# A change to a kernel

A Trainium2 kernel in Tile. Each change is traced through the code before it is run; then its result is given, and at the end why.

## The inputs

From the reference program:

~~~python
D_MODEL = 1024
BATCH = 1
SEQ = 128
DEPTH = 2
DEC_BATCH = 1
DEC_SEQ = 512
PAST_LEN = 128
GRID_W = 64
EPS = 1e-6
CHUNK = 64
SHORT_CONV = 3
N_EVEN = (DEPTH + 1) // 2
N_ODD = DEPTH // 2
HY_W = D_MODEL // 2
HY_ORDER = 2
HY_EMB = 33
HY_BANDS = (HY_EMB - 1) // 2
HY_FILTER_HIDDEN = 64
HY_TARGET = 1e-2
HY_FAST = 0.3
HY_SLOW = 1.5
M_HEADS = 4
M_DH = (D_MODEL // 2) // M_HEADS
M_W = M_HEADS * M_DH
EV_CONV = 3 * HY_W + 2 * M_W
EV_PROJ = EV_CONV + 2 * M_W + 4 * M_HEADS
EV_OUT_IN = HY_W + M_W
SSD_INNER = 2 * D_MODEL
SSD_HEADDIM = 64
SSD_HEADS = SSD_INNER // SSD_HEADDIM
SSD_GROUPS = 8
SSD_HPG = SSD_HEADS // SSD_GROUPS
SSD_STATE = 128
SSD_CONV_DIM = SSD_INNER + 2 * SSD_GROUPS * SSD_STATE
OD_PROJ = SSD_INNER + SSD_CONV_DIM + 2 * SSD_HEADS
FFN_HIDDEN = -(-8 * D_MODEL // (3 * 256)) * 256
kernel_name = "hybrid_hyena_mlstm_ssd_prefix_diffusion_step"
~~~

The reference program's inputs, by name, type and shape:

~~~text
x_prompt: float32 [1, 128, 1024]
x_sample: float32 [1, 512, 1024]
state_mlstm_C: float32 [1, 1, 2, 4, 128, 128]
state_mlstm_n: float32 [1, 1, 2, 4, 128]
state_mlstm_m: float32 [1, 1, 2, 4]
state_ssd: float32 [1, 1, 2, 32, 64, 128]
c: float32 [1, 1024]
c_ctx: float32 [1024]
mod_w: float32 [2, 1024, 6144]
mod_b: float32 [2, 6144]
norm1_g: float32 [2, 1024]
norm2_g: float32 [2, 1024]
ffn_w1: float32 [2, 1024, 2816]
ffn_w3: float32 [2, 1024, 2816]
ffn_w2: float32 [2, 2816, 1024]
final_g: float32 [1024]
ev_in_w: float32 [1, 1024, 3600]
ev_conv_w: float32 [1, 3, 2560]
ev_conv_b: float32 [1, 2560]
hy_w1: float32 [1, 33, 64]
hy_b1: float32 [1, 64]
hy_w2: float32 [1, 64, 64]
hy_b2: float32 [1, 64]
hy_w3: float32 [1, 64, 2048]
hy_freq: float32 [1, 64]
hy_bias: float32 [1, 2, 512]
m_gate_b: float32 [1, 16]
m_norm_g: float32 [1, 512]
ev_out_w: float32 [1, 1024, 1024]
od_in_w: float32 [1, 1024, 6208]
od_conv_w: float32 [1, 3, 4096]
od_conv_b: float32 [1, 4096]
ssd_dt_bias: float32 [1, 2, 32]
ssd_A_log: float32 [1, 2, 32]
ssd_D: float32 [1, 32]
ssd_norm_g: float32 [1, 2048]
od_out_w: float32 [1, 2048, 1024]
~~~

## The kernel

This version passes the check below. Parts that the changes do not touch are left out, as marked.

~~~python
import numpy as np
import concourse.bass as bass
import concourse.tile as tile
from concourse import mybir
F32 = mybir.dt.float32
F32R = mybir.dt.float32r
BF16 = mybir.dt.bfloat16
AF = mybir.ActivationFunctionType
ALU = mybir.AluOpType
T = 640
NC = 128
TA = 384
SEGS = ((0, 128), (128, 384), (384, 640))
GRP = ((0, 384), (384, 640))
CLS = ((0, 128, 0), (128, 640, 1))
LAG = 3
HT = 1
HS = "f00 f01 h2 x e2 i00 i01 f10 f11 e3 i10 e3 i11"
HM = (0, 1, 2)
WT = ("wraw", "whi", "wlo", "wraw", "whi", "wlo", "wraw")
RA = (0, 1, 2, 3)
LM = 7
START = 'sssmmrmmmrmmmmmrgsssmmmmmmmmmmr'
G0 = 4
AV = (True, True)
KT = 2
MB = 2
WB = 5
TP = (2, 4, 6)
# ... lines 30 to 36 stand in the diff
PS = dict(mm=4, aux=3, md=1)
PM = dict(mm=3, aux=5)
HB = 10
NE = 2
MD = 0
DL = 3
PD = "md"
PI = "md"
# ... lines 45 to 51 stand in the diff
    return w.reshape(k, 128, m, 128).transpose(2, 0, 1, 3)
def units(tiles):
    t = tiles.reshape(-1, 8, 128, 128)
    return np.ascontiguousarray(t.transpose(0, 2, 1, 3))
def quads(tiles):
    m, k = tiles.shape[0] // 2, tiles.shape[1] // 2
    t = tiles.reshape(m, 2, k, 2, 128, 128).transpose(0, 3, 4, 1, 2, 5)
    return np.ascontiguousarray(t).reshape(m, 2, 128, 256 * k)
def cols(v):
    return np.ascontiguousarray(v.reshape(-1, 128).T)
def layout(P):
    P = {k: np.asarray(v) for k, v in P.items()}
    A = {}
    x = np.concatenate([P["x_prompt"][0], P["x_sample"][0]], 0)
# ... lines 66 to 77 left out
    w13, w2, w2q = [], [], []
    for l in range(2):
        a = np.stack([weight_tiles(P["ffn_w1"][l]), weight_tiles(P["ffn_w3"][l])], 1)
        w13.append(a.reshape(22, 2, 2, 4, 128, 128).transpose(0, 2, 4, 1, 3, 5).reshape(22, 2, 128, 1024))
# ... lines 82 to 84 left out
    A["w13"] = np.ascontiguousarray(np.stack(w13))
# ... lines 86 to 89 left out
def parts(x64):
# ... lines 91 to 93 left out
    hi = b.astype(np.uint32).view(np.float32).reshape(x.shape)
    return hi, (x64 - hi).astype(np.float32)
# ... lines 96 to 115 left out
def hy_feats(L, idx):
# ... lines 117 to 122 left out
    return feats[idx].T, t[idx]
EV_ORDER = list(range(12))
def even_layout(P, A, ng, modb):
# ... lines 126 to 128 left out
    wg = np.zeros((1024, 128), np.float32)
    gb = np.zeros((128, 1), np.float32)
    for q, c in enumerate((0, 8, 4, 12)):
        wg[:, 32 * q:32 * q + 4] = w[:, 3584 + c:3588 + c]
        gb[32 * q:32 * q + 4, 0] = P["m_gate_b"][0][c:c + 4]
    A["evw"] = units(np.concatenate([weight_tiles(wg), wt[16:20], wt[12:16], wo, wt[EV_ORDER]], 0))
# ... lines 135 to 150 left out
    A["hya"] = np.concatenate([P["hy_w1"][0]] + [a for a, _ in fl + fc], 1)
    tc = np.concatenate([b.reshape(-1, 128) for _, b in fl + fc], 0)
# ... lines 153 to 188 left out
def odd_layout(P, A):
# ... lines 190 to 212 left out
    ind = np.zeros((128, 2, 2, 128), np.float32)
    for p in range(128):
        b, d, role, h = p // 32, p // 16 % 2, p // 4 % 4, p % 4
        dm[p, h] = 1
        for s in range(2):
            row = 64 * (role % 2) + 32 * d + 4 * (4 * s + b) + h
            if role < 2:
                selq[row, s, d, p] = 1
            else:
                selv[row, s, p] = 1
        if role < 2:
            onv[p] = 1
        else:
            onq[p, d] = 1
            ind[p, d, h // 2, 64 * (h % 2):64 * (h % 2) + 64] = 1
    A.update(selq=selq, selv=selv, onq=onq, onv=onv, dmask=dm, ind=ind)
class Kern:
    def __init__(self, tc, I, O, dbg=None):
        self.tc, self.nc, self.I, self.O, self.dbg = tc, tc.nc, I, O, dbg
    def dump(self, name, tile_ap, idx=None):
        if self.dbg is not None and name in self.dbg:
            o = self.O[name]
            self.nc.gpsimd.dma_start(o if idx is None else o[idx], tile_ap)
    def build(self):
        tc = self.tc
        with tc.tile_pool(name="const", bufs=1) as cp, \
             tc.tile_pool(name="w", bufs=1) as wp, \
             tc.tile_pool(name="hbuf", bufs=1) as hp, \
             tc.tile_pool(name="tmp", bufs=1) as tp, \
             tc.tile_pool(name="dram", bufs=1, space=bass.MemoryType.DRAM) as dp:
            self.cp, self.wp, self.hp, self.tp, self.dp = cp, wp, hp, tp, dp
            self.modA, self.bg, self.rp, self.flip, self.mid = {}, [], None, True, False
            self.even()
            rp = tc.tile_pool(name="root", bufs=1, side="right", reuse_waits="tile")
            self.rp = rp.__enter__()
            with self.psum("f", mm=3, aux=3, md=2):
                self.ffn(0, lambda d: self.ev_out(1, [d], "ab"))
                self.odd()
                rp.__exit__(None, None, None)
                self.xp.__exit__(None, None, None)
# ... lines 253 to 255 left out
    class PsumPhase:
        def __init__(self, k, name):
            self.k, self.pool = k, k.tc.tile_pool(name="ps" + name, bufs=1, space=bass.MemoryType.PSUM,
                                                  reuse_waits="tile")
# ... lines 260 to 263 left out
    def tick(self, n=1):
        for _ in range(n):
# ... lines 266 to 274 left out
    def even(self):
        nc, tc, I = self.nc, self.tc, self.I
# ... lines 277 to 279 left out
        with tc.tile_pool(name="mat", **right) as matp:
            with tc.tile_pool(name="qkv", **right) as vp:
                with self.psum("s", **PS), tc.tile_pool(name="filt", **right) as fp:
                    a, b, sq = self.consts(vp)
                    self.nq = vp
                    m = self.mod_0([(self.wp, t, 3 if t == "wraw" else 2) for t in WT] +
                                   [(fp, "kb", 6)] * 6 + [(fp, "modr", MB)] * 2 + [(fp, "kb", 6)])
                    gens = dict(m=m, s=self.sines(fp, a, b), r=self.norm_0(sq))
# ... lines 288 to 296 left out
                    self.filter_loads(fp, self.mu[:, 0:1])
                    self.load_mats(matp, self.hL[LM].bitcast(F32)[:, 0:1])
                    f = self.filter(fp, h2)
                    for _ in f:
                        pass
                    self.bg.append(self.mod(0, (2, 3, 4, 5), fp, self.mu[:, 0:1]))
# ... lines 303 to 308 left out
                with self.psum("m", **PM), tc.tile_pool(name="ml", **right) as mp:
# ... lines 310 to 313 left out
            with self.psum("h", fw=4, iv=3, md=1), tc.tile_pool(name="hy", **right) as yp:
# ... lines 315 to 322 left out
                for i, step in enumerate(HS.split()):
                    if i == MD:
                        self.bg.append(self.mod(1, HM, self.wp))
# ... lines 326 to 328 left out
                    elif step[0] == "x":
                        self.yH, self.yL = [], []
                        self.y_tiles(range(4, 8))
                        for h in range(4):
                            self.split(self.k4[:, h], self.yH[h], self.yL[h])
# ... lines 334 to 347 left out
                for d in range(4):
                    for s, e, q in ((0, 128, 0), (128, 640, 1)):
                        z = self.z[d][:, s + q:e + q]
                        self.split(z, self.yH[4 + d][:, s:e], self.yL[4 + d][:, s:e])
    def y_tiles(self, ds):
        for d in ds:
            self.yH.append(self.hb("H", d))
            self.yL.append(self.hb("L", d))
# ... lines 356 to 370 left out
    def conv_pads(self, p, n=2):
        nc = self.nc
        self.U, self.nconv = [], 0
        for i in range(n):
            u = p.tile([128, 643], F32, name=f"U{i}")
            nc.gpsimd.memset(u[:, 0:130:129], 0.0)
            nc.gpsimd.memset(u[:, 642:643], 0.0)
            self.U.append(u)
    def load_mats(self, p, after=None):
        nc, I = self.nc, self.I
        if after is not None:
# ... lines 382 to 389 left out
    def load_inv(self, p, m, after=None):
        nc, I = self.nc, self.I
        if after is not None:
# ... lines 393 to 401 left out
    def split(self, src, h, lo, eng=None):
        self.nc.scalar.activation(h, src, AF.Copy)
        (eng or self.nc.vector).tensor_tensor(lo, src, h.bitcast(F32), op=ALU.subtract)
    def sine(self, a, b, ps, fr, fb):
# ... lines 406 to 409 left out
        nc.vector.tensor_scalar(b, b, magic, None, op0=ALU.subtract)
# ... lines 411 to 416 left out
    def filter_loads(self, p, after):
# ... lines 418 to 423 left out
        for i in range(4):
# ... lines 425 to 429 left out
            nc.vector.tensor_tensor(w[64:128, cs], r[64:128], w[64:128, cs].bitcast(F32), op=ALU.subtract)
        self.fl["hyw3"] = w
    def sines(self, p, a, b):
# ... lines 433 to 439 left out
        for i, (u, v) in enumerate(uv):
# ... lines 441 to 444 left out
        for i, (u, v) in enumerate(uv):
# ... lines 446 to 454 left out
            nc.vector.tensor_tensor(h2l[:, cs], u, h2[0:64, cs].bitcast(F32), op=ALU.subtract)
            self.h2 = h2, h2l
            yield
    def filter(self, p, h2):
# ... lines 459 to 462 left out
        tt, pool, add, sub = nc.vector.tensor_tensor, nc.gpsimd.tensor_tensor, ALU.add, ALU.subtract
        fl = lambda v: v.rearrange("p a b -> p (a b)")
        for o, half in [(o, h) for o in range(2) for h in range(2)]:
            acc = self.t(p, (128, 2, 256), "kacc", 1)
            parts_ = []
            for ut in range(2):
# ... lines 469 to 472 left out
                pool(f[:, 1], d[:, 0], d[:, 1], op=sub)
                pool(f[:, 2], s[:, 0], s[:, 1], op=sub)
# ... lines 475 to 477 left out
                self.split(fl(f), fl(H), fl(L))
# ... lines 479 to 498 left out
            for q, v in enumerate((s, d)):
# ... lines 500 to 502 left out
            self.split(fl(f), fl(H), fl(L))
# ... lines 504 to 514 left out
    def windowed(self, p, h2, o, half, c0, tcol, acc, first):
# ... lines 516 to 518 left out
        for j in range(2):
# ... lines 520 to 531 left out
            if first and j == 0:
# ... lines 533 to 539 left out
        nc.vector.tensor_tensor(fl(kw[1]), fl(kw[0]), fl(kw[1]), op=ALU.subtract)
# ... lines 541 to 554 left out
    def conv(self, p, y, w, raw=None):
        nc = self.nc
        U = self.U[self.nconv % len(self.U)]
        self.nconv += 1
        src = ((1, 0, p[0][:, 0:128]), (130, 128, p[0][:, 128:384]), (386, 384, p[1][:, 0:256]))
        for o, t, q in src:
            n = q.shape[-1]
            if raw is None:
                nc.scalar.activation(U[:, o:o + n], q, AF.Copy)
            else:
                nc.vector.tensor_tensor(U[:, o:o + n], q, self.rb[:, t:t + n], op=ALU.mult)
        if raw is not None:
            b = self.shifts(raw, p)
            for o, e, c in ((1, 129, 0), (130, 642, 1)):
                nc.scalar.activation(U[:, o:e], U[:, o:e], AF.Identity, bias=b[:, c:c + 1])
        nc.scalar.activation(y, U[:, 1:642], AF.Identity, scale=w[:, 1:2], bias=w[:, 3:4])
        nc.vector.scalar_tensor_tensor(y, U[:, 0:641], w[:, 0:1], y, op0=ALU.mult, op1=ALU.add)
        nc.vector.scalar_tensor_tensor(y, U[:, 2:643], w[:, 2:3], y, op0=ALU.mult, op1=ALU.add)
    def hy_forward(self, p, half, o):
# ... lines 574 to 576 left out
        for ci in range(2):
# ... lines 578 to 580 left out
            nc.vector.tensor_tensor(af[:, 256:512], z[:, 129:385], z[:, 640:384:-1], op=ALU.subtract)
            nc.vector.tensor_tensor(af[:, 512:576], z[:, 0:64], z[:, 127:63:-1], op=ALU.add)
            nc.vector.tensor_tensor(af[:, 576:640], z[:, 0:64], z[:, 127:63:-1], op=ALU.subtract)
# ... lines 584 to 591 left out
        self.split(pa, fl(aH), fl(aL))
        self.split(pd, fl(dH), fl(dL))
        self.split(pc[:, 0:256], cH, cL)
        src = {"a": (aH, aL), "d": (dH, dL)}
        Y = {}
        for par in range(2):
            C, S = self.ps("fw"), self.ps("fw")
            for ps, q, (H, L) in ((C, 2 * par, src["ad"[par]]), (S, 2 * par + 1, src["da"[par]])):
                for f in range(2):
                    o_ = ps[:, 256 * f:256 * f + 256]
                    for tt in range(2):
                        mh, ml = (self.fwd[q, s][:, tt, 128 * f:128 * f + 128] for s in range(2))
                        nc.tensor.matmul(o_, mh, H[:, tt], start=tt == 0, stop=False)
                        nc.tensor.matmul(o_, mh, L[:, tt], start=False, stop=False)
                        nc.tensor.matmul(o_, ml, H[:, tt], start=False, stop=tt == 1)
# ... lines 607 to 610 left out
            if half:
                slots = [self.hb(x, 2 * par + i, 512) for i in range(2) for x in "HL"]
# ... lines 613 to 625 left out
        slots = [self.t(p, (128, 256), f"Yc{i}", 2, F32R) for i in range(4)]
# ... lines 627 to 629 left out
    def hy_inverse(self, p, half, o, Y):
        nc = self.nc
        for ci in range(2):
# ... lines 633 to 637 left out
            U, V = self.ps("iv"), self.ps("iv")
            terms = [(U, Y["re", 0], 0), (V, Y["im", 0], 3), (U, Y["im", 1], 1), (V, Y["re", 1], 2)]
            for i, (ps, (H, L), q) in enumerate(terms):
                for f in range(2):
# ... lines 642 to 645 left out
                    if i == f == 0:
                        for x in Y["im", 0]:
                            nc.tensor.matmul(U[:, 0:258], x[:, cs], self.fix, start=False, stop=False)
                    nc.tensor.matmul(ps[:, 0:258], h, ml, start=False, stop=i >= 2 and f == 1)
            Uc = self.ps("iv")
            for q, nm in enumerate(("re", "im")):
# ... lines 652 to 655 left out
            us = self.t(p, (128, 390), "us", 1)
            nc.scalar.activation(us[:, 0:258], U[:, 0:258], AF.Copy, scale=pv)
            nc.scalar.activation(us[:, 258:390], Uc[:, 0:132], AF.Copy, scale=pvc)
            y = self.t(p, (128, 641), "hyy", 1)
            stt, add, sub = nc.vector.scalar_tensor_tensor, ALU.add, ALU.subtract
            nc.gpsimd.memset(y[:, 128:129], 0.0)
            stt(y[:, 129:385], V[:, 1:257], pv, us[:, 1:257], op0=ALU.mult, op1=add)
            stt(y[:, 640:384:-1], V[:, 0:256], pv, us[:, 0:256], op0=ALU.mult, op1=sub)
            nc.gpsimd.tensor_tensor(y[:, 0:64], us[:, 259:323], us[:, 325:389], op=add)
            nc.gpsimd.tensor_tensor(y[:, 127:63:-1], us[:, 258:322], us[:, 324:388], op=sub)
            stt(z[:, 0:385], z[:, 0:385], self.hyb[:, o, ct:ct + 1], y[:, 0:385], op0=ALU.mult, op1=add)
            stt(z[:, 385:641], z[:, 385:641], self.hyb[:, o, ct:ct + 1], y[:, 385:641], op0=ALU.mult, op1=sub)
            nc.gpsimd.tensor_tensor(z, z, gate, op=ALU.mult)
    def spectral(self, p, C, S, kC, kS, n, fix, out):
        nc = self.nc
        tmp = [self.t(p, (128, 512), f"spt{i}", 2) for i in range(4)]
        t1, t2, t3, t4 = (v[:, 0:n] for v in tmp)
        nc.vector.tensor_tensor(t1, C, kC, op=ALU.mult)
        nc.vector.tensor_tensor(t2, S, kS, op=ALU.mult)
        nc.vector.tensor_tensor(t3, C, kS, op=ALU.mult)
        nc.vector.tensor_tensor(t4, S, kC, op=ALU.mult)
        nc.gpsimd.tensor_tensor(t3, t3, t4, op=ALU.add)
        if fix:
            nc.vector.tensor_tensor(t3[0:1, 0:fix], t1[0:1, 0:fix], t2[0:1, 0:fix], op=ALU.add)
        nc.gpsimd.tensor_tensor(t1, t1, t2, op=ALU.subtract)
        self.split(t1, out[0], out[1])
        self.split(t3, out[2], out[3])
    def mlstm_in(self, p, get):
        nc, I = self.nc, self.I
# ... lines 685 to 689 left out
        for g, (s, e) in enumerate(GRP):
# ... lines 691 to 703 left out
        for h in range(4):
            pr = self.block(get, (9 + h) * 8, self.hH, self.hL)
            y = self.t(self.cv, (128, 641), "stage", 2)
            for g, (s, e) in enumerate(GRP):
# ... lines 708 to 711 left out
        nc, I = self.nc, self.I
# ... lines 713 to 741 left out
    def mlstm_gates(self, p, G1):
        nc, I = self.nc, self.I
# ... lines 744 to 754 left out
        stt(LF, G1[64:128], 0.0, l1, op0=ALU.min, op1=ALU.subtract)
        MM = self.t(p, (128, T), "rb")
# ... lines 757 to 768 left out
        nc.vector.tensor_tensor(u, G1[0:64], B, op=ALU.subtract)
        nc.vector.tensor_tensor(MN[64:128], B, M, op=ALU.subtract)
# ... lines 771 to 784 left out
        for d, r, c in ((0, slice(0, 4), 127), (1, slice(32, 36), 0)):
            nc.sync.dma_start(self.O["m"][d], M[r, c:c + 1])
# ... lines 787 to 796 left out
        nc, I = self.nc, self.I
# ... lines 798 to 817 left out
    def mlstm(self, p):
        nc, I = self.nc, self.I
# ... lines 820 to 842 left out
        for i, (d, c) in enumerate(seq):
# ... lines 844 to 860 left out
            else:
                nc.sync.dma_start(self.O["mC"][d], new)
        def out(c, h_):
# ... lines 864 to 867 left out
            nc.vector.tensor_reduce(r[:, 1], sq, axis=mybir.AxisListType.X, op=ALU.add)
# ... lines 869 to 877 left out
        for c in range(5):
# ... lines 879 to 890 left out
            for d in range(2):
# ... lines 892 to 895 left out
                W = self.t(p, (128, 512), "r", NR)
                nc.scalar.activation(W, g, AF.Exp)
                sw = self.t(p, (128, 512), "r", NR)
                stt(sw, S, float(128 ** -0.5), W, op0=ALU.mult, op1=ALU.mult)
                SW.append(sw)
                if c:
# ... lines 902 to 904 left out
                    W = self.t(p, (128, 512), "r", NR)
                    nc.scalar.activation(W, g, AF.Exp)
                    qa = self.t(p, (128, 4, 128), f"mQA{d}", 1)
                    nc.gpsimd.tensor_tensor(qa, q4[:, :, cs], W.rearrange("p (h t) -> p h t", h=4), op=ALU.mult)
# ... lines 909 to 936 left out
    def odd(self):
        nc, tc, I = self.nc, self.tc, self.I
# ... lines 939 to 943 left out
        with tc.tile_pool(name="yz", **right) as zp:
# ... lines 945 to 948 left out
            with tc.tile_pool(name="gate", **right) as self.gp:
                with tc.tile_pool(name="ssd", **right) as sp:
# ... lines 951 to 957 left out
    def od_out(self, acc, ng, gates):
        nc, tc, I = self.nc, self.tc, self.I
        right = dict(bufs=1, side="right", reuse_waits="tile")
        g1 = self.modA[1, 2]
        with tc.tile_pool(name="yk", **right) as kp, tc.tile_pool(name="nrmo", **right) as self.nq:
            yH, yL = [], []
            for k in range(12):
                if k == 8:
                    for _ in gates:
                        pass
                H, L = [self.t(kp, (128, T), f"h{x}{k}", 1, F32R) if k < 8 else self.hb(x, k - 4) for x in "HL"]
                y = self.yz[k // 2][:, k % 2]
                nc.scalar.activation(H, y, AF.Copy, scale=ng[:, k:k + 1])
                nc.vector.scalar_tensor_tensor(L, y, ng[:, k:k + 1], H.bitcast(F32), op0=ALU.mult, op1=ALU.subtract)
# ... lines 972 to 975 left out
            self.bg.append(self.mod(1, [v for v in range(6) if v not in HM], self.nq))
            oH, oL = [], []
            for k in range(12, 16):
                H, L = [self.hb(x, k - 12) for x in "HL"]
                y = self.yz[k // 2][:, k % 2]
                nc.vector.scalar_tensor_tensor(y, y, ng[:, k:k + 1], rs, op0=ALU.mult, op1=ALU.mult)
                self.split(y, H, L)
                oH.append(H)
                oL.append(L)
            for d in range(8):
                pr = self.block(get, d * 12, yH, yL, "ab")
                t = self.t(self.nq, (128, T), "ot", 2)
# ... lines 988 to 996 left out
    def open_x(self, src):
# ... lines 998 to 1000 left out
        if src is not None:
            self.load_x(src)
    def load_x(self, src, after=None):
        for d in range(8):
            if after is not None:
                self.nc.gpsimd.tensor_copy(self.x[d][:, 0:1], after)
            self.nc.sync.dma_start(self.x[d], src[d])
    def ssd(self, p, acc):
        nc, I = self.nc, self.I
# ... lines 1010 to 1029 left out
        QT, VT = self.ssd_dt(p, k, pd)
        i0 = 8
        for g in range(8):
            if g % 4 == 0:
                LT, RV, R = self.ssd_rows(p, k, QT, VT, g // 4)
# ... lines 1035 to 1053 left out
    def ssd_gate(self, get, i0, g, acc):
        nc, p = self.nc, self.gp
        for b in range(2):
# ... lines 1057 to 1059 left out
            for gg, (s, e) in enumerate(GRP):
                nc.vector.tensor_tensor(u[:, s:e], pr[gg][:, 0:e - s], self.rb[:, s:e], op=ALU.mult)
            hb = self.shifts(p, pr, 0.5)
            for s, e, c in CLS:
                nc.scalar.activation(th[:, s:e], u[:, s:e], AF.Tanh, scale=0.5, bias=hb[:, c:c + 1])
                nc.scalar.activation(u[:, s:e], u[:, s:e], AF.Identity, scale=0.5, bias=hb[:, c:c + 1])
# ... lines 1066 to 1073 left out
    def ssd_dt(self, p, k, pr):
# ... lines 1075 to 1078 left out
        for g, (s, e_) in enumerate(GRP):
            nc.vector.tensor_tensor(v[:, s:e_], pr[g][:, 0:e_ - s], self.rb[:, s:e_], op=ALU.mult)
# ... lines 1081 to 1092 left out
        V = e
# ... lines 1094 to 1099 left out
        nc.vector.tensor_tensor(dt, dt, V, op=ALU.subtract)
# ... lines 1101 to 1124 left out
        for x in (dt, V):
            t = qv[:, len(out)]
            nc.scalar.activation(t, x, AF.Copy)
            nc.vector.tensor_tensor(t[64:128], x[64:128], t[64:128].bitcast(F32), op=ALU.subtract)
            out.append(t)
        return out
    def ssd_rows(self, p, k, QT, VT, s):
        nc = self.nc
        LT = []
        RV = self.t(p, (128, T), "RV", 1, F32R)
        selq = self.t(p, (128, 2, 2, 128), "S0", 1, F32R)
        nc.gpsimd.dma_start(selq, self.I["selq"])
        for d in range(3):
            src, sel, on, out = (VT, k["selv"][:, s], k["onv"], RV)
            if d < 2:
                out = self.t(p, (128, T), f"LT{d}", 1, F32R)
                src, sel, on = QT, selq[:, s, d], k["onq"][:, d:d + 1]
                LT.append(out)
            for a, b in GRP:
                ps = self.ps("aux")
                nc.tensor.matmul(ps[:, 0:b - a], sel, src[:, a:b], start=True, stop=True)
# ... lines 1146 to 1155 left out
    def ssd_group(self, p, k, g, cv, LT, RV, R, idb, mkb):
        nc, I = self.nc, self.I
# ... lines 1158 to 1181 left out
        E, W, EA = {}, {}, {}
# ... lines 1183 to 1191 left out
        def state(d, c):
# ... lines 1193 to 1197 left out
            if c == 0:
                new = self.t(p, (128, 4, 64), "xw", 2)
                nc.scalar.activation(fl(new), ps, AF.Copy)
                nc.sync.dma_start(self.O["sS"][g, d], fl(new))
# ... lines 1202 to 1258 left out
    def hb(self, x, k, n=T):
        return self.t(self.hp, (128, 644), f"h{x}{k}", 1, F32R)[:, 0:n]
    def t(self, pool, shape, tag, bufs=1, dt=F32):
        return pool.tile(list(shape), dt, name=tag, tag=tag, bufs=bufs)
    def consts(self, p):
        nc, cp, I = self.nc, self.cp, self.I
# ... lines 1265 to 1287 left out
    def raw_unit(self, src, n=1024):
        r = self.t(self.wp, (128, 1024), "wraw", 3)[:, 0:n]
        self.nc.sync.dma_start(r, src)
        return r
    def mod_0(self, slots):
# ... lines 1293 to 1296 left out
        def load(n, gate=None):
            for _ in range(n):
# ... lines 1299 to 1301 left out
                if gate is not None and i < 15:
# ... lines 1303 to 1339 left out
    def mod(self, l, which, pool, after=None):
        nc = self.nc
        def load(i):
            src = self.I["modw"][6 * l + which[i // 8] - 2, i % 8]
            if pool is self.wp:
                return self.raw_unit(src)
            r = self.t(pool, (128, 1024), "modr", MB)
            if after is not None and i < 2:
                nc.gpsimd.tensor_copy(r[:, 0:1], after)
            nc.sync.dma_start(r, src)
            return r
        n = 8 * len(which)
        rs = [load(i) for i in range(1 if pool is self.wp else MB)]
        for i, v in enumerate(which):
# ... lines 1354 to 1369 left out
            m = self.cp.tile([128, 8, 2], F32, name=f"mod{l}_{v}")
            src = pt[:, 0:256].rearrange("p (h j c) -> p j h c", h=2, j=4)
            mv = m.rearrange("p (j h) c -> p j h c", h=2)
            nc.vector.tensor_tensor(mv, src[:, :, :, 0:2], self.modb[:, l, v].rearrange("p (j h) c -> p j h c", h=2),
# ... lines 1374 to 1379 left out
    def rstd_bc(self, order=range(8), add=None, n=7, sq=(("acc", 1), ("sq", 4)), bits=False):
        nc = self.nc
        accs = []
        for i, d in enumerate(order):
            t = self.t(self.nq, (128, T), *sq[i > 0]) if i or sq[0] else self.t(self.rp, (128, T), "rb")
# ... lines 1385 to 1390 left out
        self.rb = self.rstd_from(accs, 1.0 / 1024, bits)
        yield
    def rstd_from(self, accs, scale, bits=False):
        *_, rb = self.rstd_steps(accs, scale, bits)
        return rb
    def rstd_steps(self, accs, scale, bits):
# ... lines 1397 to 1399 left out
        for b in range(5):
            for i, a in enumerate(accs):
                nc.tensor.matmul(pc[:, b:b + 1], a[:, 128 * b:128 * b + 128], self.ones[:, 0:1],
                                 start=i == 0, stop=i == len(accs) - 1)
        r = self.t(self.nq, (128, 5), "rst", 2)
        ri = self.t(self.nq, (128, 5), "rsti", 2)
        v = self.t(self.nq, (128, 5), "rstv", 2)
# ... lines 1407 to 1412 left out
        rb = self.t(self.rp or self.nq, (128, T), "rb", 1)
        yield
        for s, e in GRP:
# ... lines 1416 to 1423 left out
            nc.scalar.activation(rb[:, s:e], out[:, 0:e - s], AF.Copy)
        yield rb
# ... lines 1426 to 1434 left out
    def rsqrt_bits(self, out, ms, scale, t):
# ... lines 1436 to 1439 left out
        for _ in range(3):
# ... lines 1441 to 1443 left out
    def norm_0(self, more):
        nc = self.nc
        k4 = self.t(self.cv, (128, 4, T), "k4")
        sq = [k4[:, i] for i in range(4)] + [self.t(self.cv, (128, 641), "stage", 2)[:, 0:T] for _ in range(2)]
        sq += more
        for d in range(8):
            nc.scalar.activation(sq[d], self.x[d], AF.Square)
        for i, (a, b) in enumerate(((0, 1), (2, 3), (4, 5), (0, 2), (6, 7), (4, 6), (0, 4))):
            (nc.gpsimd if i in RA else nc.vector).tensor_tensor(sq[a], sq[a], sq[b], op=ALU.add)
        rb = self.rstd_steps(sq[:1], 1.0 / 1024, True)
        next(rb)
        yield
        rb = next(rb)
        for d in range(8):
            (nc.gpsimd if d in XP else nc.vector).tensor_tensor(self.x[d], self.x[d], rb, op=ALU.mult)
# ... lines 1459 to 1461 left out
        for d in range(8):
            hH, hL = self.hb("H", d), self.hb("L", d)
            tt = self.t(self.cv, (128, 641), "stage", 2)[:, 0:T]
            for s, e, c in CLS:
                a, b = A[:, d, c:c + 1], sh[:, d, c:c + 1]
                if d in TP:
                    nc.scalar.activation(tt[:, s:e], self.x[d][:, s:e], AF.Identity, scale=a, bias=b)
                else:
                    nc.vector.tensor_scalar(tt[:, s:e], self.x[d][:, s:e], a, b, op0=ALU.mult, op1=ALU.add)
            nc.scalar.activation(hH, tt, AF.Copy)
            (nc.gpsimd if d in LP else nc.vector).tensor_tensor(hL, tt, hH.bitcast(F32), op=ALU.subtract)
# ... lines 1473 to 1476 left out
    def unit_split(self, src, eng=None):
        r = self.raw_unit(src.rearrange("p k c -> p (k c)"))
        h, lo = [self.t(self.wp, (128, 1024), f"w{x}", 2, F32R) for x in ("hi", "lo")]
        self.split(r, h, lo, eng)
        return h, lo
    def stream(self, src, pool=0):
        nc = self.nc
        have = {}
        def get(i):
            u = i // 8
            if u not in have:
                if len(have) > 1:
                    del have[min(have)]
                have[u] = self.unit_split(src[u], nc.gpsimd if u < pool else None)
            h, lo = have[u]
            j = (i % 8) * 128
            return h[:, j:j + 128], lo[:, j:j + 128]
# ... lines 1494 to 1496 left out
    def blocks(self, get, which, rh, rl, ks=None):
        nc = self.nc
        n, T_ = len(rh), rh[0].shape[-1]
        P = [(self.ps(tag)[:, 0:384], self.ps(tag)[:, 0:T_ - 384]) for _, tag in which]
        for k0, k1 in ks or ((0, n),):
            for (i0, _), (pA, pB) in zip(which, P):
                for k in range(k0, k1):
                    h, lo = get(i0 + k)
                    f, l = k == 0, k == n - 1
                    if k == 4 and self.mid:
                        self.tick()
                    nc.tensor.matmul(pA, h, rh[k][:, 0:384], start=f, stop=False)
                    nc.tensor.matmul(pB, h, rh[k][:, 384:T_], start=f, stop=False)
                    nc.tensor.matmul(pA, h, rl[k][:, 0:384], start=False, stop=False)
                    nc.tensor.matmul(pB, h, rl[k][:, 384:T_], start=False, stop=False)
                    nc.tensor.matmul(pA, lo, rh[k][:, 0:384], start=False, stop=l)
                    nc.tensor.matmul(pB, lo, rh[k][:, 384:T_], start=False, stop=l)
        self.tick()
        return P
    def ffn(self, l, last):
        nc = self.nc
        g2 = self.modA[l, 5]
        right = dict(bufs=1, side="right", reuse_waits="tile")
        with self.tc.tile_pool(name=f"hT{l}", **right) as hq, self.tc.tile_pool(name=f"fw{l}", **right) as wq:
# ... lines 1521 to 1535 stand in the diff
                    uL.append(L)
                if l == 0:
                    raw = self.raw_h(fp, self.modA[1, 1], self.modA[1, 0])
                    for d in range(8):
                        self.residual(d, self.block(get2, 4 * d, uH, uL, "ab"), g2)
                        next(raw)
                    next(raw)
                else:
                    self.nq = fp
                    self.finish(hq, 0, uH, uL, g2)
    def raw_h(self, p, A, sh):
        nc = self.nc
        self.nq = p
        rstd = self.rstd_bc(add=nc.gpsimd.tensor_tensor, sq=(None, ("u", 4)))
        self.hH, self.hL = [], []
        for d in range(8):
            H, L = [self.hb(x, (d + 4) % 8, 642) for x in "HL"]
            nc.scalar.activation(H[:, 640:642], sh[:, d], AF.Copy)
            nc.gpsimd.tensor_tensor(L[:, 640:642], sh[:, d], H[:, 640:642].bitcast(F32), op=ALU.subtract)
            for s, e, c in CLS:
                nc.scalar.activation(H[:, s:e], self.x[d][:, s:e], AF.Copy, scale=A[:, d, c:c + 1])
                nc.vector.scalar_tensor_tensor(L[:, s:e], self.x[d][:, s:e], A[:, d, c:c + 1],
                                               H.bitcast(F32)[:, s:e], op0=ALU.mult, op1=ALU.subtract)
# ... lines 1559 to 1562 left out
        next(rstd)
        yield
    def norm_quads(self, hq, fp, A, sh, last):
        nc = self.nc
        X = {}
        N = 322
        vec, sub = nc.vector.tensor_tensor, ALU.subtract
        def parts_of(n, p, nms, tag):
            H, L = (self.t(p, (128, n), f"h{x}{tag}", 1, F32R) for x in "HL")
            for i, nm in enumerate(nms):
                X[nm] = tuple(v[:, N * i:N * i + N] for v in (H, L))
            return H, L
        self.nq = fp
        rstd = self.rstd_bc(PAIRS, nc.gpsimd.tensor_tensor, NA, (None, ("u", 4)))
# ... lines 1577 to 1583 stand in the diff
                for s, e, o, c in ((0, 128, 2, 0), (128, 320, 2, 1), (320, 640, 4, 1)):
                    if SC(d, s):
                        nc.scalar.activation(tt[:, s + o:e + o], self.x[d][:, s:e], AF.Copy, scale=A[:, d, c:c + 1])
                    else:
                        nc.vector.tensor_scalar(tt[:, s + o:e + o], self.x[d][:, s:e], A[:, d, c:c + 1], None,
                                                op0=ALU.mult)
                next(rstd)
                b.append(tt)
            b1, b2 = b
            P1 = parts_of(2 * N, hq, (("B11", k), ("T1", k)), f"B{k}")
            P2 = parts_of(2 * N, self.hp, (("B21", k), ("B22", k)), f"{k + 4}")
            P3 = parts_of(3 * N, hq, (("T2", k), ("T3", k), ("T4", k)), f"T{k}")
            a, z, z2 = slice(0, N), slice(N, 2 * N), slice(N, 3 * N)
            self.split(b1[:, a], P1[0][:, a], P1[1][:, a])
            pool, other = (nc.gpsimd.tensor_tensor, nc.gpsimd) if k < 3 else (vec, None)
            self.split(b2, *P2, other)
            t = self.t(fp, (128, 1024), "wg", 2)
            pool(t[:, z], b2[:, z], b1[:, z], op=sub)
            vec(b1[:, z], b1[:, z], b1[:, a], op=sub)
            vec(t[:, a], b2[:, z], b1[:, z], op=sub)
            vec(t[:, 2 * N:3 * N], t[:, a], b2[:, a], op=sub)
            self.split(t[:, a], P3[0][:, a], P3[1][:, a])
            self.split(b1[:, z], P1[0][:, z], P1[1][:, z])
# ... lines 1607 to 1657 stand in the diff
                             ("S4", "A12", "S2", ALU.subtract), ("S3", "A11", "A21", ALU.subtract)):
            A[nm] = self.t(wq, (128, 512), "ws", 4)[:, 0:n]
            self.nc.gpsimd.tensor_tensor(A[nm], A[a], A[b], op=op)
        return A
    def quad_parts(self, A, n, where):
        W = {}
        for nms, p, tag, bufs in where:
            h, lo = (self.t(p, (128, 512 * len(nms)), *(("wg", 2) if tag == "g" else ("w" + x + tag, bufs)), F32R)
                     for x in ("hi", "lo"))
            for i, nm in enumerate(nms):
                c = slice(n * i, n * i + n)
                self.split(A[nm], h[:, c], lo[:, c])
                W[nm] = h[:, c], lo[:, c]
        return W
    def quad_products(self, W, X, K, N, ahead, late):
        nc = self.nc
        ab = ("A11", "B11"), ("A12", "B21"), ("S4", "B22"), ("S2", "T2"), ("S3", "T3"), ("S1", "T1"), ("A22", "T4")
        def product(i, k):
            h, lo = (v[:, 128 * k:128 * k + 128] for v in W[ab[i][0]])
# ... lines 1677 to 1683 stand in the diff
            product(i, k)
        def more(i):
            if i not in P:
                P[i] = self.ps("ab")[:, 0:N]
                for k in range(K):
                    product(i, k)
            return P[i]
        return more
    def pair_block(self, p, wq, src, U, e, g):
        nc = self.nc
        n, N = 384, 320
        r1, r2 = [self.raw_unit(src[i], 2 * n) for i in range(2)]
        pool, vec, add, sub = nc.gpsimd.tensor_tensor, nc.vector.tensor_tensor, ALU.add, ALU.subtract
# ... lines 1697 to 1706 stand in the diff
        nc.scalar.activation(c12, more(2), AF.Copy)
# ... lines 1708 to 1739 stand in the diff
        pool(s0[:, 2:N], s0[:, 2:N], rb1, op=mul)
        nc.scalar.activation(s0[:, 2:130], s0[:, 2:130], AF.Silu, bias=s0[:, 0:1])
# ... lines 1742 to 1752 stand in the diff
        vec(u3, u3, more(6), op=sub)
        vec(u3[:, 2:N], u3[:, 2:N], rb1, op=mul)
        self.tick()
        stt(s0[:, 2:130], u3[:, 2:130], u3[:, 0:1], s0[:, 2:130], op0=add, op1=mul)
        stt(s0[:, 130:N], u3[:, 130:N], u3[:, 1:2], s0[:, 130:N], op0=add, op1=mul)
        stt(s1[:, 2:N], c22[:, 2:N], c22[:, 1:2], s1[:, 2:N], op0=add, op1=mul)
        return a, b
    def residual(self, d, p, g):
        for s, e in SEGS:
            self.residual_part(d, *((p[0], 0) if s < TA else (p[1], TA)), s, e, g)
    def finish(self, p, i0, uH, uL, g2):
        nc = self.nc
        g = self.ng[:, 4, :, 0:1]
        n = len(uH)
        for gi, (s, e) in enumerate(GRP):
            get = self.stream(self.I["w2"][1])
            accs = []
            o2 = [self.t(p, (128, 2, e - s), f"h{'HL'[gi]}T{i}") for i in range(4)]
            out = lambda d: o2[d // 2][:, d % 2]
            for d in range(8):
                q = self.ps("ab")[:, 0:e - s]
                for k in range(n):
                    h, lo = get(i0 + d * n + k)
                    nc.tensor.matmul(q, h, uH[k][:, s:e], start=k == 0, stop=False)
                    nc.tensor.matmul(q, h, uL[k][:, s:e], start=False, stop=False)
                    nc.tensor.matmul(q, lo, uH[k][:, s:e], start=False, stop=k == n - 1)
# ... lines 1779 to 1782 left out
                t = self.t(p, (128, 644), f"h{'HL'[d % 2]}B{d // 2}")[:, s:e]
# ... lines 1784 to 1788 left out
                if d in XG[gi]:
                    nc.scalar.activation(out(d), x, AF.Copy, scale=g[:, d])
            rb = self.rstd_grp(p, accs, s, e)
            for d in range(8):
                if d in XG[gi]:
                    nc.gpsimd.tensor_tensor(out(d), out(d), rb[1], op=ALU.mult)
                else:
                    nc.vector.scalar_tensor_tensor(out(d), self.x[d][:, s:e], g[:, d], rb[0], op0=ALU.mult,
                                                   op1=ALU.mult)
                if gi and d in DS:
                    nc.sync.dma_start(self.O["y"][:, d, s:e], out(d))
                elif d % 2:
                    nc.sync.dma_start(self.O["y"][:, d - 1:d + 1, s:e], o2[d // 2])
    def rstd_grp(self, p, accs, s, e):
        nc = self.nc
        n = (e - s) // 128
        pc = self.ps("md")
        for b in range(n):
            for i, a in enumerate(accs):
                nc.tensor.matmul(pc[:, b:b + 1], a[:, 128 * b:128 * b + 128], self.ones[:, 0:1],
                                 start=i == 0, stop=i == len(accs) - 1)
        w = self.t(self.nq, (128, 32), "rstg")
        r, ri, v = (w[:, 8 * i:8 * i + n] for i in range(3))
        self.rsqrt(ri, pc[:, 0:n], 1.0 / 1024, v, r)
        dg = accs[-1]
        nc.vector.tensor_tensor(dg.rearrange("p (b t) -> p b t", t=128),
                                self.ident.unsqueeze(1).to_broadcast([128, n, 128]),
                                ri.unsqueeze(2).to_broadcast([128, n, 128]), op=ALU.mult)
        q = self.ps("md")
# ... lines 1818 to 1824 stand in the diff
        c = 0 if s == 0 else 1
        self.nc.vector.scalar_tensor_tensor(self.x[d][:, s:e], q[:, s - o:e - o], g[:, d, c:c + 1],
                                            self.x[d][:, s:e], op0=ALU.mult, op1=ALU.add)
OUTS = {"y": (128, 8, T), "mC": (2, 128, 4, 129), "m": (2, 4, 1), "sS": (8, 2, 128, 256)}
LOG1P = [1.9999999998090061, 0.6666667902642587, 0.3999871124729074, 0.28620207400155695, 0.2139856057490361, 0.24393907879219473]
def kernel(**inputs):
    import concourse.bacc as bacc
    from concourse.bass_utils import run_bass_kernel_spmd
    A = layout(inputs)
    nc = bacc.Bacc("TRN2", target_bir_lowering=False, num_devices=1)
    I = {k: nc.dram_tensor("in_" + k, v.shape, mybir.dt.from_np(v.dtype), kind="ExternalInput").ap()
         for k, v in A.items()}
    O = {k: nc.dram_tensor("out_" + k, s, F32, kind="ExternalOutput").ap() for k, s in OUTS.items()}
    with tile.TileContext(nc, schedule_with_timeline_sim=True) as tc:
        Kern(tc, I, O).build()
    r = run_bass_kernel_spmd(nc, [{"in_" + k: v for k, v in A.items()}], core_ids=[0])
    return unpack({k: r.results[0]["out_" + k] for k in OUTS})
def unpack(R):
    y = R["y"].transpose(1, 0, 2).reshape(1024, T).T
    C = R["mC"].transpose(0, 2, 1, 3)[None, None]
    f = np.ascontiguousarray
    return (f(y[None, :128]), f(y[None, 128:]), f(C[..., :128]), f(C[..., 128]), R["m"].reshape(1, 1, 2, 4),
            f(R["sS"].reshape(8, 2, 128, 4, 64).transpose(1, 0, 3, 4, 2).reshape(1, 1, 2, 32, 64, 128)))
DBG = {}
~~~

## The check

Each version is built for the chip and then run in the instruction-level simulator with its race detector on. The run must end, and the outputs must be finite and agree with the reference within bounds. A version can fail by a data race, a semaphore race, a deadlock, NaN or inf, wrong values, a read of memory that it has not written, or a refusal by the build. The simulator fills memory that was never written with NaN and refuses most reads of bytes that still belong to an earlier tile. Tile gives a tile its slot at its first write; tiles of one tag take their slots in the order in which the code first writes them, while other ready work may be reordered; a deadlock over slots is found when the kernel is built.

## Change 1, to the kernel above

~~~diff
--- before.py
+++ after.py
@@ -30,7 +30,7 @@
 XP = (4, 5, 6, 7)
 LP = (1, 3, 5, 7)
 NPL = 12
-XG = (range(8), (1, 3, 5))
+XG = (range(5), (1, 3))
 DS = (0, 1)
 NF = 7
 NR = 8
@@ -45,7 +45,6 @@
 SC = lambda d, s: d < 4
 NA=5
 PAIRS = (0, 4, 1, 5, 2, 6, 3, 7)
-LATE = 5
 CHUNKS = ((0, 6), (6, 12), (12, 18), (18, 22))
 def weight_tiles(w):
     k, m = w.shape[0] // 128, w.shape[1] // 128
@@ -1521,15 +1520,17 @@
             with self.tc.tile_pool(name=f"ffn{l}", **right) as fp:
                 X = self.norm_quads(hq, fp, self.modA[l, 4], self.modA[l, 3], last)
                 get2 = self.stream(self.I["w2"][l])
+                hid = lambda j: self.hidden(fp, wq, self.I["w13"][l, j], X, j == 0, j % 2, (j + 1) % 6 % 2)
+                h = hid(0)
                 for c, (j0, j1) in enumerate(CHUNKS[:3]):
-                    U = self.hidden_quads(fp, wq, self.I["w13"][l, j0:j1], X, c == 0)
+                    U, h = self.hidden_quads(fp, wq, hid, j0, h)
                     for e in range(4):
                         self.pair_block(fp, wq, self.I["w2q"][l, c, e], U, e, g2)
                 uH, uL = [], []
                 for j in range(18, 22):
-                    a, b = self.hidden(fp, wq, self.I["w13"][l, j], X, False)
+                    h = h if j == 18 else hid(j)
                     H, L = [self.hb(x, j - 18) for x in "HL"]
-                    for i, v in enumerate((a, b)):
+                    for i, v in enumerate(h):
                         q = slice(320 * i, 320 * i + 320)
                         self.split(v[:, 2:322], H[:, q], L[:, q])
                     uH.append(H)
@@ -1577,7 +1578,7 @@
         for k in range(4):
             b = []
             for d in (k, k + 4):
-                tt = self.t(fp, (128, 2 * N), "nt", 4)
+                tt = self.t(fp, (128, 2 * N), f"nt{k % 2}", 2)
                 nc.gpsimd.tensor_copy(tt.rearrange("p (h n) -> p h n", n=N)[:, :, 0:2],
                                       sh[:, d].unsqueeze(1).to_broadcast([128, 2, 2]))
                 last(d)
@@ -1607,51 +1608,49 @@
             self.split(t[:, z2], P3[0][:, z2], P3[1][:, z2], other)
         next(rstd)
         return X
-    def hidden_quads(self, p, wq, src, X, first):
+    def hidden_quads(self, p, wq, hid, j, ahead):
         U = {}
         N = 320
-        pool, vec, sub = self.nc.gpsimd.tensor_tensor, self.nc.vector.tensor_tensor, ALU.subtract
+        pool, sub = self.nc.gpsimd.tensor_tensor, ALU.subtract
         both = lambda v, n: v[:, 0:2 * n].rearrange("p (h n) -> p h n", n=n)[:, :, n - N:n]
         t4 = self.t(p, (128, 2 * N), "t4")
-        def put(k, nms, v, dst):
+        def put(k, nms, v, dst, i=0):
             n = len(nms)
+            dst = [d[:, N * i:N * (i + n)] for d in dst]
             self.split(both(v, 322) if n == 2 else v, *(both(d, N) if n == 2 else d for d in dst))
             for i, nm in enumerate(nms):
                 U[nm, k] = tuple(d[:, N * i:N * i + N] for d in dst)
         hb = lambda i: [self.hb(x, i) for x in "HL"]
         us = lambda: [self.t(p, (128, T), "u", 4, F32R) for _ in "HL"]
-        fs = lambda: [self.t(wq, (128, 1024), f"w{x}f", 2, F32R) for x in ("hi", "lo")]
+        fs = lambda i: [self.t(wq, (128, 1024), f"w{x}f{i}", 1, F32R) for x in ("hi", "lo")]
         for k in range(3):
-            a, b = self.hidden(p, wq, src[2 * k], X, first and k == 0)
+            a, b = hid(j + 2 * k) if k else ahead
             t1 = a[:, 324:644]
             pool(t1, b[:, 2:322], a[:, 2:322], op=sub)
+            f = hb(3 * k) if k < 2 else fs(0)
+            put(k, ("B11", "T1"), a, f)
+            a2, b2 = hid(j + 2 * k + 1)
+            b21, b22, t3, t2 = a2[:, 2:322], b2[:, 2:322], a2[:, 324:644], b2[:, 324:644]
+            pool(t3, b22, b[:, 2:322], op=sub)
             if k < 2:
-                put(k, ("B11", "T1"), a, hb(3 * k))
-            a2, b2 = self.hidden(p, wq, src[2 * k + 1], X, False)
-            b21, b22, t3, t2 = a2[:, 2:322], b2[:, 2:322], a2[:, 324:644], b2[:, 324:644]
+                put(k, ("B21", "T3"), a2, us() if k else hb(1))
+            else:
+                put(k, ("B21",), b21, f, 2)
+            pool(t2, b22, t1, op=sub)
             if k < 2:
-                pool(t3, b22, b[:, 2:322], op=sub)
-                put(k, ("B21", "T3"), a2, us() if k else hb(1))
-                pool(t2, b22, t1, op=sub)
                 put(k, ("B22", "T2"), b2, us() if k else hb(2))
-                pool(t4[:, N * k:N * k + N], t2, b21, op=sub)
-            else:
-                f1, f2 = fs(), fs()
-                put(k, ("B11", "T1"), a, f1)
-                put(k, ("B21",), b21, [v[:, 0:N] for v in f2])
-                put(k, ("B22",), b22, [v[:, 2 * N:3 * N] for v in f1])
-                vec(t2, b22, t1, op=sub)
-                put(k, ("T2",), t2, [v[:, 2 * N:3 * N] for v in f2])
-                vec(t3, b22, b[:, 2:322], op=sub)
-                put(k, ("T3",), t3, [v[:, N:2 * N] for v in f2])
-                t5 = b[:, 324:644]
-                vec(t5, t2, b21, op=sub)
-                g = [self.t(p, (128, 1024), "wg", 2, F32R) for _ in "HL"]
-                self.split(t4, *(v[:, 0:2 * N] for v in g))
-                self.split(t5, *(v[:, 2 * N:3 * N] for v in g))
-                for i in range(3):
-                    U["T4", i] = tuple(v[:, N * i:N * i + N] for v in g)
-        return U
+            t5 = t4[:, N * k:N * k + N] if k < 2 else b21
+            pool(t5, t2, b21, op=sub)
+        ahead = hid(j + 6)
+        f = fs(1)
+        put(2, ("B22", "T2"), b2, f)
+        put(2, ("T3",), t3, f, 2)
+        g = [self.t(p, (128, 1024), "wg", 2, F32R) for _ in "HL"]
+        self.split(t4, *(v[:, 0:2 * N] for v in g))
+        self.split(t5, *(v[:, 2 * N:3 * N] for v in g))
+        for i in range(3):
+            U["T4", i] = tuple(v[:, N * i:N * i + N] for v in g)
+        return U, ahead
     def quad_sums(self, wq, r1, r2, n):
         A = {"A11": r1[:, 0:n], "A21": r1[:, n:2 * n], "A12": r2[:, 0:n], "A22": r2[:, n:2 * n]}
         for nm, a, b, op in (("S1", "A21", "A22", ALU.add), ("S2", "S1", "A11", ALU.subtract),
@@ -1677,7 +1676,7 @@
             xh, xl = X[ab[i][1], k]
             nc.tensor.matmul(P[i], h, xh, start=k == 0, stop=False)
             nc.tensor.matmul(P[i], h, xl, start=False, stop=False)
-            self.latest = nc.tensor.matmul(P[i], lo, xh, start=False, stop=k == K - 1)
+            nc.tensor.matmul(P[i], lo, xh, start=False, stop=k == K - 1)
         P = {i: self.ps("ab")[:, 0:N] for i in ahead}
         order = [(i, k) for i in ahead for k in range(K)]
         for i, k in sorted(order, key=lambda o: o[1] == K - 1) if late else order:
@@ -1697,10 +1696,9 @@
         W = self.quad_parts(self.quad_sums(wq, r1, r2, n), n,
                             ((("A11", "A12"), self.wp, "", 2), (("S4", "S2"), self.wp, "", 2),
                              (("S3", "S1"), self.wp, "", 2), (("A22",), p, "e", 1)))
-        with self.tc.issue_after(self.latest.ins):
-            more = self.quad_products(W, U, 3, N, range(LATE) if e == 0 else (0, 1, 2), e == 0)
+        more = self.quad_products(W, U, 3, N, (0, 1, 2), False)
         u = self.t(p, (128, 322), "ft", 1)[:, 0:N]
-        c11, c21, c12, c22 = [v[:, 322 * i:322 * i + N] for v in [self.t(p, (128, 644), "nt", 4) for _ in range(2)]
+        c11, c21, c12, c22 = [v[:, 322 * i:322 * i + N] for v in [self.t(p, (128, 644), "nt1", 2) for _ in range(2)]
                               for i in range(2)]
         nc.scalar.activation(u, more(0), AF.Copy)
         vec(c11, more(1), u, op=add)
@@ -1708,32 +1706,32 @@
         for a, b, c in ((0, 128, 0), (128, N, 1)):
             self.residual_part(2 * e, c11, 0, a, b, g)
         vec(u, more(3), u, op=add)
-        vec(c21, more(4), u, op=add)
-        p5 = more(5)
+        vec(c22, more(5), u, op=add)
+        pool(c12, c12, c22, op=add)
         self.tick()
-        vec(u, p5, u, op=add)
-        vec(c22, p5, c21, op=add)
+        p4 = more(4)
+        vec(c21, p4, u, op=add)
+        vec(c22, p4, c22, op=add)
         vec(c21, c21, more(6), op=sub)
-        pool(c12, c12, u, op=add)
         for d, v in ((2 * e, c12), (2 * e + 1, c22)):
             nc.scalar.activation(v, v, AF.Copy, scale=g[:, d, 1:2])
             pool(self.x[d][:, N:T], self.x[d][:, N:T], v, op=add)
         for a, b, c in ((0, 128, 0), (128, N, 1)):
             self.residual_part(2 * e + 1, c21, 0, a, b, g)
         self.tick()
-    def hidden(self, p, wq, src, X, first):
+    def hidden(self, p, wq, src, X, first, n, f):
         nc = self.nc
         N = 322
         r1, r2 = [self.raw_unit(src[i]) for i in range(2)]
         pool, vec, add, sub = nc.gpsimd.tensor_tensor, nc.vector.tensor_tensor, ALU.add, ALU.subtract
         stt, mul = nc.vector.scalar_tensor_tensor, ALU.mult
         W = self.quad_parts(self.quad_sums(wq, r1, r2, 512), 512,
-                            ((("A11", "A12"), self.wp, "", 2), (("S4", "S2"), wq, "f", 2),
+                            ((("A11", "A12"), self.wp, "", 2), (("S4", "S2"), wq, f"f{f}", 1),
                              (("S3", "S1"), p, "g", 1), (("A22",), p, "e", 1)))
         more = self.quad_products(W, X, 4, N, (0, 1, 2, 3, 6) if first else (0, 1, 2), first)
         rb1, rb2 = self.rb[:, 0:320], self.rb[:, 320:640]
         u = self.t(p, (128, N), "ft", 1)
-        a, b = [self.t(p, (128, 2 * N), "nt", 4) for _ in range(2)]
+        a, b = [self.t(p, (128, 2 * N), f"nt{n}", 2) for _ in range(2)]
         s0, u3, s1, c22 = [v[:, N * i:N * i + N] for v in (a, b) for i in range(2)]
         nc.scalar.activation(u, more(0), AF.Copy)
         vec(s0, more(1), u, op=add)
@@ -1742,11 +1740,11 @@
         nc.scalar.activation(s0[:, 130:N], s0[:, 130:N], AF.Silu, bias=s0[:, 1:2])
         nc.scalar.activation(s1, more(2), AF.Copy)
         vec(u, more(3), u, op=add)
-        vec(u3, more(4), u, op=add)
-        p5 = more(5)
-        vec(u, p5, u, op=add)
-        vec(c22, p5, u3, op=add)
-        pool(s1, s1, u, op=add)
+        vec(c22, more(5), u, op=add)
+        pool(s1, s1, c22, op=add)
+        p4 = more(4)
+        vec(u3, p4, u, op=add)
+        vec(c22, p4, c22, op=add)
         pool(s1[:, 2:N], s1[:, 2:N], rb2, op=mul)
         nc.scalar.activation(s1[:, 2:N], s1[:, 2:N], AF.Silu, bias=s1[:, 1:2])
         pool(c22[:, 2:N], c22[:, 2:N], rb2, op=mul)
@@ -1818,7 +1816,7 @@
         for b in range(n):
             nc.tensor.matmul(q[:, 128 * b:128 * b + 128], self.ones, dg[:, 128 * b:128 * b + 128],
                              start=True, stop=True)
-        rb = self.t(self.nq, (128, 644), "nt", 4)[:, 0:e - s]
+        rb = self.t(self.nq, (128, 644), "nt0", 2)[:, 0:e - s]
         nc.scalar.activation(rb, q[:, 0:e - s], AF.Copy)
         return q[:, 0:e - s], rb
     def residual_part(self, d, q, o, s, e, g):
~~~

### Trace

1. The hunks, in order.
 - `XG` becomes `(range(5), (1, 3))`. It selects the engine in `finish`. `LATE` goes.
 - `ffn`: a `hid` lambda with `n = j % 2` and `f = (j + 1) % 6 % 2`. `hid(0)` is made early, and each chunk's first hidden pair is passed on as `h`.
 - `norm_quads`: tag `nt` with 4 slots becomes `nt0`/`nt1` with 2 each.
 - `hidden_quads`: `fs(i)` now has tags `whif{i}`/`wlof{i}` with `bufs=1`. `put` gains an offset. The third pair is laid out anew, and `hid(j + 6)` is called before the last puts.
 - `quad_products`: `self.latest` is gone.
 - `pair_block`: `issue_after` is gone, products 5 and 4 swap, and its tiles come from `nt1`.
 - `hidden`: S4/S2 go into tag `f{f}` with one slot, outputs into `nt{n}`, and products 5 and 4 swap.
 - `rstd_grp`: `rb` is in `nt0`.

2. `XG`. With `gi = 0`, d = 0..4 are copied with scale and multiplied by `rb[1]` on gpsimd. The others run `scalar_tensor_tensor` on vector with `rb[0]`, a PSUM view as the one PSUM input. With `gi = 1` the same test picks 1 and 3. Both places test `d in XG[gi]`, so `out(d)` is written before the pool multiply. GpSimd reads `rb[1]`, which is the SBUF tile. This closes.

3. Product algebra in `hidden`. Before: u = P0+P3, u3 = P4+u, u = P5+u, c22 = P5+u3, s1 = P2+u. Now: c22 = P5+u, s1 = P2+c22, u3 = P4+u, c22 = P4+c22. The sums are equal. Each vector op has one PSUM operand and the pool op has only SBUF operands. `pair_block` does the same: c12 += P5+u, c21 = P4+u, c22 = P4+P5+u. The pool read of `c22` precedes the vector overwrite in code, so Tile tracks it as WAR.

4. `nt` tags. In `norm_quads`, k = 0 uses two `nt0` slots, k = 1 two `nt1`, and k = 2 `nt0` again after k = 0's splits. In `hidden_quads`, `hid(0)` holds `nt0` and `hid(1)` holds `nt1`. `hid(2)` needs `nt0`, and a, b of pair 0 are last read by `pool(t3, b22, b[:, 2:322])`, `put(k, ("B11", "T1"), a, f)` and `pool(t2, b22, t1)`, all before it in code. `hid(6)` needs `nt0`. The a, b of `hid(4)` are read last by `pool(t2, b22, t1, op=sub)`, and t5 for k = 2 is `b21` in `nt1`. `hid(6)` therefore does not block on anything after it. `pair_block` takes `nt1` after the puts from a2, b2, and `ahead` stays in `nt0`. Closed.

5. `put` offsets. For B11,T1 with i = 0, `dst` is [0:640] and `both(d, 320)` gives two runs of 320. B21 with i = 2 goes to [640:960] of a 1024-wide tile. B22,T2 and T3 fill `fs(1)` in the same way, with b2 = (b22, t2) and t3 in a2[324:644] written earlier by pool. Every range is written under the name later read. In `put(2, ("T3",), t3, f, 2)` the source survives, since t5 overwrote only b21, after B21 was split.

6. Tags with one slot. `quad_parts` forms `"w" + x + tag`. With tag `f0` that is `whif0`/`wlof0` in pool `wq`, and `fs(0)` forms `f"w{x}f{i}"` = `whif0`/`wlof0`, also in `wq`. They share one slot each. Values of f, from `(j + 1) % 6 % 2`:
 - j = 0: 1; j = 1: 0; j = 2: 1; j = 3: 0; j = 4: 5 % 2 = 1; j = 5: 6 % 6 = 0, so 0; j = 6: 1.

7. First trips, chunk 0. `hid(0)` puts S4/S2 in `f1`, `hid(1)` in `f0`, `hid(2)` in `f1`, `hid(3)` in `f0`. Each earlier tile is released by its own matmuls, all of which precede the next user. `f = hb(3 * k)` for k = 0, 1 touches no `wq` slot. These close.

8. Trip k = 2. `hid(4)` uses `f1`. Then `f = hb(3 * k) if k < 2 else fs(0)` followed by `put(k, ("B11", "T1"), a, f)` first writes new `whif0`/`wlof0` tiles, after `hid(3)`'s are released. Next comes `a2, b2 = hid(j + 2 * k + 1)`, which is `hid(5)` with f = 0. Its `quad_parts` wants another `whif0` tile by `self.split(A["S4"], ...)`. Can the `fs(0)` tile be released by then?

9. The `fs(0)` tile has later accessors. `put(k, ("B21",), b21, f, 2)` writes its columns 640:960, and the `pair_block` matmuls read B11, T1 and B21 of k = 2 from it. The release depends on all of them. The B21 write reads `a2[:, 2:322]`, which is `hid(5)`'s s0: that comes from products 0, 1, 3, 4 and 6, and product 3 is `("S2", "T2")` feeding `u`, while a2's other half u3 uses products 0, 3, 4 and 6. Is s0 alone independent of S2? s0 = P0+P1 uses A11 and A12 only, so B21's own write might precede S4/S2. The cycle should therefore be followed through the readers.

10. The readers: `pair_block` products take `("S4", "B22")` with `U["B22", 2]`, split from `b2`, whose c22 half is t2 and whose s1 half includes P3 = S2·T2 and P5. Those need `hid(5)`'s S2 tile. In `quad_products` the `fs(0)` operands B11, B21 (products 0, 1) and T1 (product 5) are matmuls traced after `hid(5)`'s. Product 5's T1 matmul is traced after the product 2 and 3 groups, which need B22 and T2. PSUM slots of `hid(5)` and `hid(6)` also come before those of the pair block.

11. Direct chain: `hid(5)` S2 split waits for the `whif0` slot. The slot waits for product 5 of all four `pair_block` calls. Those accumulate and take PSUM slots after product 2 (B22 from b2), and b2's s1 waits for `hid(5)`'s P3, which reads S2. The last pair block's PSUM and `wp` slots can only follow those of the first, whose evacuation of product 2 waits on B22. The chain closes on itself. Would a second slot break it? `fs` and `quad_parts` both ask for 1 (`bufs` is the given 1), so there is none.

12. `fs(1)` is taken after `hid(6)` (f = 1) has used `f1`, and `hid(7)` uses `f0` after the pair blocks. The clash is only j = 5, 11, 17, and it is certain at j = 5 of layer 0.

13. Removing `issue_after` and `self.latest` drops an ordering hint only: the data edges remain with Tile. No other fault was found. The forecast is that scheduling will stop on the one-slot `whif0`/`wlof0` tags in the first chunk, a deadlock found at build.

Verdict before the run: it deadlocks (chance of passing: 4 in 100).

### Result

The version deadlocked.

~~~text
DeadlockException: Deadlock detected!
Tile hH4_11142 (needed by I-11144, InstActivation from kernel.py::1554) is waiting for a slot of tag 'hH4' (without tag= or offset=, a tile's tag is its name) of pool 'hbuf' (bufs=1); all of that tag's slots are held by hH4_5834.
Tile hH5_11181 (needed by I-11183, InstActivation from kernel.py::1554) is waiting for a slot of tag 'hH5' (without tag= or offset=, a tile's tag is its name) of pool 'hbuf' (bufs=1); all of that tag's slots are held by hH5_5935.
Tile hH6_11227 (needed by I-11229, InstActivation from kernel.py::1554) is waiting for a slot of tag 'hH6' (without tag= or offset=, a tile's tag is its name) of pool 'hbuf' (bufs=1); all of that tag's slots are held by hH6_6035.
Tile hH7_11267 (needed by I-11269, InstActivation from kernel.py::1554) is waiting for a slot of tag 'hH7' (without tag= or offset=, a tile's tag is its name) of pool 'hbuf' (bufs=1); all of that tag's slots are held by hH7_6134.
Tile whie_7151 (needed by I-7153, InstActivation from kernel.py::402) is waiting for a slot of tag 'whie' (without tag= or offset=, a tile's tag is its name) of pool 'ffn0' (bufs=1); all of that tag's slots are held by whie_6999.
Tile wg_7145 (needed by I-7149, InstActivation from kernel.py::402) is waiting for a slot of tag 'wg' (without tag= or offset=, a tile's tag is its name) of pool 'ffn0' (bufs=2); all of that tag's slots are held by wg_6993, wg_6994.
Tile ws_7129 (needed by I-7130, InstTensorTensor from kernel.py::1659) is waiting for a slot of tag 'ws' (without tag= or offset=, a tile's tag is its name) of pool 'fw0' (bufs=4); all of that tag's slots are held by ws_6975, ws_6977, ws_7125, ws_7127.
Tile wraw_7282 (needed by I-7283, InstDMACopy from kernel.py::1289) is waiting for a slot of tag 'wraw' (without tag= or offset=, a tile's tag is its name) of pool 'w' (bufs=3); all of that tag's slots are held by wraw_7121, wraw_7123, wraw_7280.
[cut]
~~~

## Trying a fix

Step 8 found it. The cut message shows `hid(5)` stuck: its S2 and S4 sums, `ws_6975` and `ws_6977`, still await their split into `whif0`, so `hid(6)`'s `ws_7129`, `wg_7145` and `whie_7151` queue behind. Trip 5 needs `f1`, and trip 6 must keep it.

~~~diff
--- before.py
+++ after.py
@@ -1521,5 +1521,5 @@
                 X = self.norm_quads(hq, fp, self.modA[l, 4], self.modA[l, 3], last)
                 get2 = self.stream(self.I["w2"][l])
-                hid = lambda j: self.hidden(fp, wq, self.I["w13"][l, j], X, j == 0, j % 2, (j + 1) % 6 % 2)
+                hid = lambda j: self.hidden(fp, wq, self.I["w13"][l, j], X, j == 0, j % 2, int(j % 6 not in (1, 3)))
                 h = hid(0)
                 for c, (j0, j1) in enumerate(CHUNKS[:3]):
~~~

Trips 4, 5 and 6 now take `f1` in turn, each released by its own matmuls, and `fs(1)` follows trip 6; `fs(0)` follows trip 3 and stays free of claims until trip 7, after the pair blocks. Chunks at 6 and 12 repeat this. No tag or space is added. The remaining risk is a second slot cycle among `nt0`, `nt1`, `wg` or PSUM that this one hid; the printed order shows none. Chance of passing: 87 in 100.

The patched version passed the check.

The run confirms that the slot cycle at the sixth hidden block is gone and that no other cycle hid behind it; the patched version was not run on a chip. The printed part of the message has no line for `whif0`. That `ws_6975` and `ws_6977` are the S2 and S4 sums of `hid(5)`, waiting for that slot, is inferred from the tile numbers and the code, and the passing patch bears it out. The patch cures the fault for the check. It gives up an overlap: `hid(4)`, `hid(5)` and `hid(6)` share the one `f1` slot in turn. Calling `fs(0)` and its first `put` after `hid(5)` is another place to mend, untested here.

## Why change 1 failed

The rule is Tile's: the next tile of a one-slot tag waits until every accessor of the tile holding its slot has run. The accessor that closes the cycle here is nearer than the pair blocks: `put(k, ("B21",), b21, f, 2)` reads s0 of `hid(5)` after its multiplication by u3, which contains the S2 product. The earlier kernel had two slots of tag `f` and called `fs()` only after the sixth hidden block.

On a chip. The build stops while the instructions are being ordered, so no program exists and nothing reaches a chip.

The trace in hindsight. Steps 6, 8 and 11 decided it: f = 0 at j = 5, the slot already taken by `fs(0)`, `bufs` of 1.

Step 9 is false in "B21's own write might precede S4/S2" and in "s0 = P0+P1 uses A11 and A12 only". s0 starts as P0 + P1, then is multiplied by u3, which is built from P0 + P3 + P4 - P6, so the B21 write already needs S2. The long route of steps 10 and 11 through `pair_block` is not needed, and its PSUM-slot part rests on lines that are left out.

The patched version changes only f and passes, so the choice of tag was the fault and the rest of the change holds in the check.

To carry over. For each tag, list the requests in code order. When all slots of the tag are held, check that every remaining read and write of the tile to be released can run without the result of the work that asks for the slot, directly or through other tiles. Splitting a two-slot tag into one-slot tags calls for this check anew.
